# A change to a kernel

A Trainium2 kernel in raw Bass. Each change is traced through the code before it is run; then its result is given, and at the end why.

## The inputs

From the reference program:

~~~python
D_MODEL = 1024
BATCH = 1
SEQ = 256
DEPTH = 2
N_MIXERS = 2
N_A = (DEPTH + 1) // 2
N_B = DEPTH // 2
LRU_WIDTH = D_MODEL
N_LRU_BLOCKS = 4
LRU_BLOCK = LRU_WIDTH // N_LRU_BLOCKS
CONV_WIDTH = 4
LRU_C = 8.0
A_MIN = 0.9
A_MAX = 0.999
HEAD_DIM = 64
N_HEADS = D_MODEL // HEAD_DIM
Q_BLOCK = 128
D_FF = int(math.ceil(8 * D_MODEL / 3 / 256)) * 256
RMS_EPS = 1e-6
DEPTH_2 = 1
MOBA_HEADS = 8
MOBA_HEAD_DIM = 64
MOBA_WIDTH = MOBA_HEADS * MOBA_HEAD_DIM
MOBA_BLOCK = 256
MOBA_TOPK = 3
MOBA_QCHUNK = 128
HGRN_HEADS = 4
HGRN_KDIM = 128
HGRN_VDIM = 128
HGRN_WIDTH = HGRN_HEADS * HGRN_VDIM
HGRN_CHUNK = 64
LOG_DECAY_MASK = -1e4
EXP_CLIP = 30.0
REL_BUCKETS = 32
REL_MAX_DIST = 2048
PLE_DIM = 256
NEG_INF = -1e30
IN_COLS = (MOBA_WIDTH,) * 4 + (HGRN_HEADS * HGRN_KDIM,) * 2 + (HGRN_WIDTH,) * 2 + (D_MODEL,) * 2
IN_WIDTH = sum(IN_COLS)
_drawn_inputs = setup_inputs
def setup_inputs(seed=0):
    out = dict(first_inputs(seed))
    for name, value in second_inputs(seed + 1).items():
        if name != "x":
            out[name + "_2"] = value
    return out
def setup_inputs(seed=0):
    import zlib
    import numpy as np
    out = dict(_drawn_inputs(seed))
    spreads = {}
    factors = {'lru_gate_b': 8.0,
     'q_norm_gain_2': 8.0,
     'k_norm_gain_2': 8.0,
     'hgrn_out_gain_2': 4.085,
     'rel_bias_2': 5.824}
    for name, (base, spread) in spreads.items():
        noise = np.random.default_rng([zlib.crc32(name.encode()), seed]).standard_normal(out[name].shape)
        drawn = base * np.exp(spread * noise) if base else spread * noise
        out[name] = jnp.asarray(drawn.astype(out[name].dtype))
    for name, factor in factors.items():
        out[name] = (out[name] * factor).astype(out[name].dtype)
    return out
~~~

## The kernel

This version passes the check below. Parts that the changes do not touch are left out, as marked.

~~~python
import math
from contextlib import ExitStack
import concourse.bass as bass
from concourse import mybir
F32 = mybir.dt.float32
F32R = mybir.dt.float32r
U32 = mybir.dt.uint32
ALU = mybir.AluOpType
ACT = mybir.ActivationFunctionType
P = 128
S = 256
D = 1024
DT = D // P
FF = 2816
PAIR = 2 * S
CHUNK = 2048
HALF = CHUNK // 2
RAWS = 4
RING = 3
AHEAD = 2
WIDE = 512
NORMS = 6
EPS = 1e-6
# ... lines 24 to 32 left out
STAGES = {}
# ... lines 34 to 82 left out
def parts_done(c, n):
    return n if c == 0 else 2 * c + 2 + n
# ... lines 85 to 87 left out
MIX_WIDE = {4: (2, 0), 5: (2, 1), 10: (6, 0), 11: (6, 1)}
# ... lines 89 to 96 left out
def build(nc, t, out):
    ctx = ExitStack()
    with ctx:
        def sb(name, shape, dt=F32):
            return ctx.enter_context(nc.sbuf_tensor(name, shape, dt))
        def sem(name):
            return ctx.enter_context(nc.semaphore(name))
        raw = sb("raw", [P, RAWS, CHUNK])
        whi = sb("whi", [P, RING, CHUNK], F32R)
        wlo = sb("wlo", [P, RING, CHUNK], F32R)
# ... lines 107 to 110 left out
        xg = sb("xg", [P, 2, PAIR])
        sq = sb("sq", [P, D])
        rs = sb("rs", [P, PAIR])
        diag = sb("diag", [P, 2, P])
        stat = sb("stat", [P, NORMS * 10])
# ... lines 116 to 122 left out
        scaled = over("scaled", 41, [P, 2, D])
# ... lines 124 to 188 left out
        bias = over("bias", 54, [P, 8, S])
# ... lines 190 to 197 left out
        ple = over("ple", 42, [P, 2, D])
# ... lines 199 to 215 left out
        s_x = [sem(f"x_in{n}") for n in range(2)]
        s_ident, s_gain, s_par, s_const, s_p, s_relb = map(
            sem, ("ident_in", "gain_in", "par_in", "const_in", "p_in", "relb_in"))
        raw_full = [[sem(f"raw_full{n}_{half}") for half in range(2)] for n in range(RAWS)]
        hi_done, lo_dve = map(sem, ("hi_done", "lo_dve"))
        chunk_done = sem("chunk_done")
        banks_read = sem("banks_read")
        gain_t, gain_done, par_t, par_done, bkt_done, bkt_out, bias_in, p_t, p_hi, p_lo = map(
            sem, ("gain_t", "gain_done", "par_t", "par_done", "bkt_done", "bkt_out", "bias_in", "p_t", "p_hi",
                  "p_lo"))
        xt_mm, x_hi, x_lo, sq_ready, ms_ready, sd_ready, rt_ready, tok_ready, mean_ready, rs_ready, h2_ready = map(
            sem, ("xt_mm", "x_hi", "x_lo", "sq_ready", "ms_ready", "sd_ready", "rt_ready", "tok_ready",
                  "mean_ready", "rs_ready", "h2_ready"))
        bout_in, fgain_in, hg_ready = map(sem, ("bout_in", "fgain_in", "hg_ready"))
        sp_abs, tap_ready, rc_hi, rc_lo, sq_dve = map(
            sem, ("sp_abs", "tap_ready", "rc_hi", "rc_lo", "sq_dve"))
        first_t, first_hi, first_lo = map(sem, ("first_t", "first_hi", "first_lo"))
        w_first = [sem(f"w_first{n}") for n in range(4)]
# ... lines 234 to 240 stand in the diff
        xt_blocks, xt_pool, xt_act = map(sem, ("xt_blocks", "xt_pool", "xt_act"))
        sig_ready, gt_blocks, gt_turned, gt_moved, g_hi, g_lo, acc_mm, acc_read = map(
            sem, ("sig_ready", "gt_blocks", "gt_turned", "gt_moved", "g_hi", "g_lo", "acc_mm", "acc_read"))
        z_mm, z_read, l_ready, pos_ready, past_t, past_ready, wt_mm, wt_read, arg_ready, w_ready, pv_mm, o_hi, o_lo = map(
            sem, ("z_mm", "z_read", "l_ready", "pos_ready", "past_t", "past_ready", "wt_mm", "wt_read", "arg_ready",
                  "w_ready", "pv_mm", "o_hi", "o_lo"))
        msq, msq_hi, msq_lo, mss, msd, mn_ready, mean_in = map(
            sem, ("msq", "msq_hi", "msq_lo", "mss", "msd", "mn_ready", "mean_in"))
        sc_mm, sc_read, nm_ready, p_exp, p_ready, pt_mm, pt_read, mpv_mm, mpv_read = map(
            sem, ("sc_mm", "sc_read", "nm_ready", "p_exp", "p_ready", "pt_mm", "pt_read",
                  "mpv_mm", "mpv_read"))
        gate_sig, ya_ready, ya_hi, ya_lo = map(sem, ("gate_sig", "ya_ready", "ya_hi", "ya_lo"))
        f_in, f_ready, k_sig, lv_sub, lv_exp, lv_ready, lv_mm, lv_read, lv_zero = map(
            sem, ("f_in", "f_ready", "k_sig", "lv_sub", "lv_exp", "lv_ready", "lv_mm", "lv_read", "lv_zero"))
        yo_mm, yo_sq, yo_sq_lo, yo_mean, yo_sd, yo_read, yb_ready, yb_hi, yb_lo = map(
            sem, ("yo_mm", "yo_sq", "yo_sq_lo", "yo_mean", "yo_sd", "yo_read", "yb_ready", "yb_hi", "yb_lo"))
        mt_mm, m_ready, m_hi, m_lo, pg_mm, pg_sig, fin_ready, y_out = map(
            sem, ("mt_mm", "m_ready", "m_hi", "m_lo", "pg_mm", "pg_sig", "fin_ready", "y_out"))
        dve_own, act_own = sem("dve_own"), sem("act_own")
        w_in = t["lru_w_in"][0].rearrange("(k p) (c n) -> c p k n", p=P, n=S)
        w_gate = [t["lru_gate_w"][0][:, 2 * n:2 * n + 2].rearrange("g n (k p) d -> p g (n k) d", p=P)
                  for n in range(2)]
        w_lru_out = t["lru_w_out"][0].rearrange("(r k p) (c n) -> c r p k n", p=P, k=4, n=WIDE)
        w_ffn_in = t["ffn_w_in"].rearrange("l (r k p) (u q n) -> l q r u p k n", p=P, k=4, u=2, n=S)
        w_ffn_out = t["ffn_w_out"].rearrange("l (k p) (c n) -> l c p k n", p=P, n=WIDE)
        w_qkv = t["attn_w_qkv"][0].rearrange("(k p) (q c n) -> q c p k n", p=P, q=3, n=S)
        w_o = t["attn_w_o"][0].rearrange("(r k p) (c n) -> c r p k n", p=P, k=4, n=WIDE)
        w_mix_wide = t["w_in_2"][0].rearrange("(r k p) (c n) -> c r p k n", p=P, k=4, n=WIDE)
# ... lines 269 to 271 left out
        w_out2 = t["w_out_2"][0].rearrange("(r k p) (c n) -> c r p k n", p=P, k=4, n=WIDE)
        w_ple = t["w_ple_2"][0].rearrange("(k p) n -> p k n", p=P)
        w_pg = t["w_ple_gate_2"][0].rearrange("(r k p) (c n) -> c r p k n", p=P, k=4, n=WIDE)
        block = ctx.enter_context(nc.Block())
        @block.sync
        def _(sp):
            def tiles(c, n):
                return raw[:, c % RAWS, :].rearrange("p (k n) -> p k n", n=n)
            def load(c, dst, src):
                half = dst.shape[1] // 2
                for part in range(2):
                    if c >= RAWS:
                        sp.wait_ge(lo_dve, parts_done(c - RAWS, (part + 1) * parts(c - RAWS) // 2))
                    rows = slice(part * half, (part + 1) * half)
                    sp.dma_start(dst[:, rows], src[:, rows]).then_inc(raw_full[c % RAWS][part], 16)
            def stage(name, src, first=0, end=None):
                c0, n, _ = STAGES[name]
                for c in range(first, n if end is None else end):
                    load(c0 + c, tiles(c0 + c, src(c).shape[-1]), src(c))
# ... lines 291 to 296 stand in the diff
            def ffn(layer):
                c0 = STAGES[f"ffn_in{layer}"][0]
                for c in range(2 * FFN_PAIRS):
                    for part in range(2):
                        sp.wait_ge(lo_dve, parts_done(c0 + c - RAWS, part + 1))
                        rows = slice(2 * part, 2 * part + 2)
                        for u in range(2):
                            sp.dma_start(tiles(c0 + c, WIDE)[:, rows, u * S:(u + 1) * S],
                                         w_ffn_in[(layer, *IN_ORDER[c], u)][:, rows])\
                                .then_inc(raw_full[(c0 + c) % RAWS][part], 16)
                    if layer == 0 and c == 3:
                        sp.dma_start(const[:, P:CONST["bucket"]], t["consts"][:, P:CONST["bucket"]])\
                            .then_inc(s_const, 16)
                    if layer == 0 and 14 <= c < 21:
                        sp.wait_ge(s_const, 16)
                        m, first = LEVELS[c - 13], CONST["levels"] + (c - 13) * P
                        sp.dma_start(const[m:, first + P // 2:first + P], t["consts"][0:P - m, first:first + P // 2])\
                            .then_inc(s_turned, 16)
                    if layer == 0 and 6 <= c < 14:
                        sp.wait_ge(bkt_out, 16)
                        sp.dma_start(bias_skew[:, c - 6, :], bass.AP(bias_dram.tensor, (c - 6) * 384, [[0, P], [1, 384]]))\
                            .then_inc(bias_rows, 16)
                c0 = STAGES[f"ffn_out{layer}"][0]
                for c in range(FFN_PAIRS):
                    for part in range(2):
                        n, k = divmod(4 * c + 2 * part, 2 * FFN_PAIRS)
                        sp.wait_ge(lo_dve, parts_done(c0 + c - RAWS, part + 1))
                        sp.dma_start(tiles(c0 + c, WIDE)[:, 2 * part:2 * part + 2], w_ffn_out[layer, n][:, k:k + 2])\
                            .then_inc(raw_full[(c0 + c) % RAWS][part], 16)
            for a in range(2):
# ... lines 327 to 332 stand in the diff
                (0, "b_in", t["lru_b_in"][0].rearrange("(t p) -> t p", p=P)),
                (0, "conv_w", t["lru_conv_w"][0].rearrange("j (t p) -> (j t) p", p=P)),
                (0, "conv_b", t["lru_conv_b"][0].rearrange("(t p) -> t p", p=P)),
                (0, "gate_b", t["lru_gate_b"][0].rearrange("g (t p) -> (g t) p", p=P)),
                (1, "lam", t["lru_lambda"][0].rearrange("(t p) -> t p", p=P)),
# ... lines 338 to 341 left out
            for tile, name, src in rows:
                r0 = COL[name] - tile * N_A
                sp.dma_start(prow[r0:r0 + src.shape[0], tile, :], src).then_inc(s_par, 16)
            for name in ("q_gain", "k_gain"):
                r0 = COL[name] - N_A
# ... lines 347 to 353 stand in the diff
            sp.dma_start(xg[:, :, :].rearrange("p a n -> p (a n)"),
                         bass.AP(t["lru_b_out"].tensor, 0, [[0, P], [1, D]])).then_inc(bout_in, 16)
            gates("gates_a", 0)
            stage("branch_a", lambda c: w_in[0])
            gates("gates_b", 1)
            sp.dma_start(p_tok[:, :, :], t["p_2"][0, 0].rearrange("(a p) d -> p a d", p=P))\
                .then_inc(s_p, 16)
            stage("branch_b", lambda c: w_in[1 + c])
            stage("lru_out", lambda c: w_lru_out[OUT_ORDER[c]])
            ffn(0)
            stage("qkv", lambda c: w_qkv[c % 3, c // 3])
            stage("attn_out", lambda c: w_o[OUT_ORDER[c]])
            ffn(1)
            stage("mix_in", lambda c: w_mix_wide[MIX_WIDE[c]] if c in MIX_WIDE else w_mix[MIX_ORDER[c]])
            stage("up_a", lambda c: w_up["w_up_a_2"][c])
            stage("up_b", lambda c: w_up["w_up_b_2"][c])
            stage("out2", lambda c: w_out2[OUT_ORDER[c]])
            stage("ple", lambda c: w_ple)
            stage("ple_gate", lambda c: w_pg[c // 2, c % 2])
            out_v = out[0].rearrange("(a p) d -> p a d", p=P)
            for j in range(3):
                cols = slice(j // 2 * WIDE, (j // 2 + 1) * WIDE)
                sp.wait_ge(fin_ready, j + 1)
                sp.dma_start(out_v[:, j % 2, cols], h[:, j % 2, cols]).then_inc(y_out, 16)
            for half in range(2):
                cols = slice(WIDE + half * S, WIDE + (half + 1) * S)
                sp.wait_ge(fin_ready, 4 + half)
                sp.dma_start(out_v[:, 1, cols], h[:, 1, cols]).then_inc(y_out, 16)
            sp.wait_ge(y_out, 80)
        @block.tensor
        def _(pe):
            def chunk_ready(i, c):
# ... lines 386 to 392 stand in the diff
                nc.tensor.matmul(dst, wh, lo, start=False, stop=False, skip_group_check=shared)
                return nc.tensor.matmul(dst, wl, hi, start=False, stop=stop, skip_group_check=shared)
            def product_tok(dst, slot, w0, hi, lo, start, stop):
                wh, wl = whi[:, slot, w0:w0 + S], wlo[:, slot, w0:w0 + S]
                nc.tensor.matmul(dst, hi, wh, start=start, stop=False)
# ... lines 398 to 415 left out
            def columns_planes(c, b, between=None):
                for m in range(2):
                    dst = bank[(b + m) % 4]
                    pe.wait_ge(banks_read, b + m + 1)
                    for k in range(DT):
# ... lines 421 to 425 left out
                        nc.tensor.matmul(dst[:, :].rearrange("p (x n) -> p x n", x=2), whi[:, c % RING, w0:w0 + P],
                                         xboth[:, :, k, :], start=k == 0, stop=False, skip_group_check=True)
                        last = nc.tensor.matmul(dst[:, 0:S], wlo[:, c % RING, w0:w0 + P], xhi[:, k, :],
# ... lines 429 to 452 left out
            def product_wide(dst, slot, k, hi, lo, start, stop):
                wh, wl = (w[:, slot, k * WIDE:(k + 1) * WIDE] for w in (whi, wlo))
# ... lines 455 to 471 left out
            def transposes(xn, j, count=None):
                for a in range(2):
                    if count is not None:
                        pe.wait_ge(banks_read, count + a + 1)
                    for m in range(2):
                        f0 = (2 * j + m) * P
                        last = nc.tensor.transpose(bank[X_BANKS[j]][:, m * S + a * P:m * S + (a + 1) * P],
                                                   h[:, a, f0:f0 + P], ident)
                last.then_inc(xt_mm, 1)
            def factor_rows(k):
# ... lines 482 to 487 left out
                if k:
                    last = nc.tensor.matmul(bank[7][:, S:S + 2], cst("anti"), stat[:, 58:60], start=True, stop=True)
                last.then_inc(mean_ready, 1)
            def outputs_wide(name, hi, lo, ready, xn, between={}):
                c0, _, b0 = STAGES[name]
                def part(c, k0, k1):
# ... lines 494 to 513 left out
                part(0, 0, 2)
                part(0, 2, 4)
                part(1, 0, 2)
                part(1, 2, 4)
                part(2, 0, 2)
                part(3, 0, 1)
                part(3, 1, 2)
                part(2, 2, 4)
                part(3, 2, 3)
                transposes(xn, 0, b0 + 4)
                part(3, 3, 4)
# ... lines 525 to 528 left out
                transposes(xn, 3)
            def keep_clock(n):
                for _ in range(n):
                    nc.tensor.matmul(bank[5][:, 0:P], rs[:, 0:P], rs[:, 0:P], start=True, stop=True)
            def first_transposes(a):
                for j in range(4):
# ... lines 535 to 541 stand in the diff
                            last.then_inc(first_t, 1)
# ... lines 543 to 549 stand in the diff
            first_transposes(0)
            first_transposes(1)
            def parameters():
                pe.wait_ge(s_par, 16 * 14)
                nc.tensor.transpose(bank[6][:, 0:N_A], prow[0:N_A, 0, :], ident[0:N_A, 0:N_A])
                nc.tensor.transpose(bank[6][:, N_A:N_A + N_B], prow[0:N_B, 1, :], ident[0:N_B, 0:N_B])\
# ... lines 556 to 579 left out
            c0, _, b0 = STAGES["rec"]
# ... lines 581 to 593 left out
            c0, _, b0 = STAGES["branch_b"]
# ... lines 595 to 599 left out
            def ffn(layer):
                c0, _, b0 = STAGES[f"ffn_in{layer}"]
# ... lines 602 to 638 left out
            c0, _, b0 = STAGES["qkv"]
# ... lines 640 to 701 left out
            c0, _, b0 = STAGES["mix_in"]
# ... lines 703 to 781 left out
            for c in range(24):
                if c == 0:
                    first_two(c0, b0, 4)
                if c in MIX_WIDE:
                    half = MIX_WIDE[c][1]
# ... lines 787 to 811 left out
            c0, _, b0 = STAGES["up_a"]
# ... lines 813 to 820 left out
            def mixed_transposes(c):
                pe.wait_ge(m_ready, 2 * c + 2)
                for n in (2 * c, 2 * c + 1):
                    for m in range(2):
                        f0 = (2 * (n % 2) + m) * P
# ... lines 826 to 841 left out
            c0, _, b0 = STAGES["up_b"]
# ... lines 843 to 855 left out
            c0, _, b0 = STAGES["out2"]
            pe.wait_ge(yo_read, 1)
            outputs_wide("out2", mhi, mlo, m_lo, 5, {(1, 2): lambda: mixed_transposes(1)})
            c0p, _, b0p = STAGES["ple"]
# ... lines 860 to 869 left out
            c0, _, b0 = STAGES["ple_gate"]
# ... lines 871 to 880 left out
            def gate_half(c, half):
                dst = bank[4 + half][:, 0:S]
                for k in range(4):
                    kk = 4 * (c - 2) + k
                    xh, xl = xhi[:, kk, P:], xlo[:, kk, P:]
                    wh, wl = (w[:, (c0 + c) % RING, k * WIDE + half * S:k * WIDE + (half + 1) * S] for w in (whi, wlo))
# ... lines 887 to 890 left out
            for c in range(4):
                chunk_ready(None, c0 + c)
                for a in range(2):
                    if c % 2 == 0:
                        pe.wait_ge(banks_read, b0 + c + a + 1)
                    if c >= 2 and a == 1:
                        for half in range(2):
                            last = gate_half(c, half)
                            if c == 3 and half == 0:
                                last.then_inc(pg_mm, 1)
                        continue
                    last = gate_part(c, a, 0, 4)
                    if c % 2 and a == 0:
                        last.then_inc(pg_mm, 1)
# ... lines 905 to 910 stand in the diff
                nc.gpsimd.tensor_copy(bucket_bias[:, first:end], relb[:, b:b + 1].broadcast_to([8, end - first]))
            nc.gpsimd.tensor_copy(bucket_bias[:, S - 16:S], relb[:, 0:16][:, ::-1]).then_inc(bkt_done, 1)
            pool.wait_ge(hi_done, parts_done(6, 2))
            for c in (7, 8, 9):
                pool.wait_ge(chunk_done, c - RING + 5)
                for n in range(2):
                    part = slice(n * HALF, (n + 1) * HALF)
                    pool.wait_ge(raw_full[c % RAWS][n], landed(c))
                    nc.gpsimd.tensor_copy(whi[:, c % RING, part], raw[:, c % RAWS, part]).then_inc(hi_done, 1)
            def x_moves(xn, half):
                pool.wait_ge(xt_blocks, XT_BLOCKS[xn, half])
                for i in range(2):
                    rows = slice(32 * i, 32 * i + 32)
# ... lines 924 to 927 left out
            for layer in range(2):
                x_moves(1 + 2 * layer, 1)
                for q in range(FFN_PAIRS):
# ... lines 931 to 933 left out
                    for i in range(2):
                        rows = slice(32 * i, 32 * i + 32)
# ... lines 936 to 944 left out
        def _(act):
# ... lines 946 to 950 left out
            def split_part(c, n):
                width = CHUNK // parts(c)
                part = slice(n * width, (n + 1) * width)
                if c == 0:
                    act.wait_ge(w_first[n], 16)
                else:
                    act.wait_ge(raw_full[c % RAWS][n], landed(c))
                nc.scalar.activation(whi[:, c % RING, part], raw[:, c % RAWS, part], ACT.Copy).then_inc(hi_done, 1)
            def split(c):
                if c >= RING:
                    act.wait_ge(chunk_done, c - RING + 5)
                for n in range(parts(c)):
                    split_part(c, n)
# ... lines 964 to 973 left out
            def x_moves(xn, half):
                act.wait_ge(xt_blocks, XT_BLOCKS[xn, half])
                for i in range(2, 4):
                    rows = slice(32 * i, 32 * i + 32)
# ... lines 978 to 981 left out
            def norm_hi(xn, j):
# ... lines 983 to 999 left out
                for m in range(2):
                    if xn == j == 0 and m == 1:
                        act.wait_ge(chunk_done, 1)
                    ins = nc.scalar.activation(xhi[:, 2 * j + m, :], src[m][:, m * S:(m + 1) * S], ACT.Identity,
                                               scale=x_gain(xn, j, m))
# ... lines 1005 to 1007 left out
            def norm_square(n, c, src=h, done=None):
                done = 4 * n + 2 * c if done is None else done
                for a in range(2):
                    k = 10 * n + 2 * c + a
                    if done:
                        act.wait_ge(sq_ready, done + a - 1)
                    nc.scalar.activation(sq[:, a * WIDE:(a + 1) * WIDE], src[:, a, c * WIDE:(c + 1) * WIDE], ACT.Square,
                                         accum_out=stat[:, k:k + 1]).then_inc(sq_ready, 1)
            def norm_squares_two(c):
                norm_square(4, c, h, 16 + 4 * c)
# ... lines 1018 to 1024 stand in the diff
            act.dma_start(prow[0:16, 0, :], t["mix_norm"].rearrange("l (t p) -> (l t) p", p=P))\
# ... lines 1026 to 1042 stand in the diff
            for j in range(4):
                norm_hi(0, j)
                if j < 3:
# ... lines 1046 to 1051 stand in the diff
                link(nc.scalar.activation(sp_a, par[:, COL["lam"]:COL["lam"] + 8], ACT.Abs))
                link(nc.scalar.activation(sp_a, sp_a, ACT.Exp, scale=-1.0))
                nc.scalar.activation(lb_b, lb_a, ACT.Exp)
                nc.scalar.activation(sp_a, sp_a, ACT.Ln, bias=1.0).then_inc(sp_abs, 1)
            def last_tap(j):
                act.wait_ge(chunk_done, STAGES["rec"][0] + j + 5)
                for m in range(2):
                    f = 2 * j + m
                    tap = COL["conv_w"] + 3 * DT + f
                    ins = nc.scalar.activation(rc[:, j, m * S:(m + 1) * S], bank[j][:, m * S:(m + 1) * S],
                                               ACT.Identity, bias=conv_bias[:, f:f + 1],
                                               scale=par[:, tap:tap + 1])
                ins.then_inc(tap_ready, 1)
            def rec_hi(j):
                act.wait_ge(banks_read, STAGES["rec"][2] + j + 5)
                nc.scalar.activation(pair(rchi, j), rc[:, j, :], ACT.Copy).then_inc(rc_hi, 1)
            def gate_sigmoids(name, n0):
                for q in range(4):
# ... lines 1070 to 1074 left out
                    for m in range(2):
                        cols = slice(m * S, (m + 1) * S)
                        f = COL["gate_b"] + DT * (q // 2) + 2 * n + m
                        ins = nc.scalar.activation((rg, ig)[q // 2][:, n, cols], bank[4 + q][:, cols],
                                                   ACT.Sigmoid, bias=par[:, f:f + 1])
                    ins.then_inc(gate_read, 1)
            def gate_decay(n0):
                act.wait_ge(lru_const, 1)
                act.wait_ge(gate_read, 2 * n0 + 4)
                for f in range(2 * n0, 2 * n0 + 4):
                    cols = slice(f % 2 * S, (f % 2 + 1) * S)
                    nc.scalar.activation(av[:, f // 2, cols], rg[:, f // 2, cols], ACT.Exp,
                                         scale=nc8[:, f:f + 1]).then_inc(a_ready, 1)
                for f in range(2 * n0, 2 * n0 + 4):
                    cols = slice(f % 2 * S, (f % 2 + 1) * S)
                    if f == 2 * n0:
                        act.wait_ge(a_ready, 4 * n0 + 4)
                    nc.scalar.activation(rg[:, f // 2, cols], rg[:, f // 2, cols], ACT.Tanh,
                                         scale=hc8[:, f:f + 1]).then_inc(a_ready, 1)
            def gate_root(n0):
                act.wait_ge(a_ready, 4 * n0 + 8)
                for n in (n0, n0 + 1):
                    nc.scalar.activation(rg[:, n, :], rg[:, n, :], ACT.Sqrt).then_inc(mult_ready, 1)
            def branch_gelu(c, j):
                act.wait_ge(chunk_done, c + 5)
                for m in range(2):
                    cols = slice(m * S, (m + 1) * S)
                    f = COL["b_in"] + 2 * j + m
                    ins = nc.scalar.activation(gel[:, j, cols], bank[j][:, cols], ACT.Gelu_apprx_tanh,
                                               bias=par[:, f:f + 1])
# ... lines 1105 to 1137 left out
            act.wait_ge(hi_done, parts_done(9, 2))
# ... lines 1139 to 1153 left out
            c0, _, b0 = STAGES["lru_out"]
# ... lines 1155 to 1166 left out
            def ffn(layer):
                xn = 1 + 2 * layer
                c0, _, b0 = STAGES[f"ffn_in{layer}"]
                def sigmoids(q):
                    act.wait_ge(chunk_done, c0 + unit_end(q) + 5)
                    if q == 0:
                        act.wait_ge(rt_ready, xn + 1)
                    if q >= 2:
                        act.wait_ge(banks_read, b0 + 2 * (q - 2) + 1 + 5)
                    for a in range(2):
                        nc.scalar.activation(sg[:, q % 2, a, :], bank[unit_bank(b0, q, a)][:, 0:S], ACT.Silu,
                                             scale=stat[:, 10 * xn + 8 + a:10 * xn + 9 + a]).then_inc(sig_ready, 1)
                def gate_hi(q):
# ... lines 1180 to 1182 left out
                    for i in range(2, 4):
                        rows = slice(32 * i, 32 * i + 32)
# ... lines 1185 to 1223 left out
                            norm_square(2, 0)
                    if c == 8:
                        norm_hi(xn + 1, 0)
                        norm_hi(xn + 1, 1)
                act.wait_ge(acc_read, 4 * layer + 4)
                if layer:
# ... lines 1230 to 1236 stand in the diff
                else:
                    norm_square(2, 1)
                    norm_root(2)
                nc.scalar.preload_act_table_set("natural_log_exp_and_others")
                if not layer:
                    norm_hi(xn + 1, 2)
                    norm_hi(xn + 1, 3)
            ffn(0)
            c0, _, b0 = STAGES["qkv"]
# ... lines 1246 to 1253 left out
            def log_ends(g):
                link(nc.scalar.activation(whole(ee), whole(ee), ACT.Exp, scale=-1.0))
                for n in range(2):
                    part = ee[:, 2 * n:2 * n + 2, :].rearrange("p a n -> p (a n)")
                    nc.scalar.activation(part, part, ACT.Ln, bias=1.0).then_inc(l_ready, 1)
# ... lines 1259 to 1297 left out
            act.wait_ge(hi_done, parts_done(STAGES["attn_out"][0] + 2, 2))
# ... lines 1299 to 1305 left out
            act.dma_start(bias[:, :, :], src).then_inc(bias_in, 16)
            act.dma_start(fgain[:, :], bass.AP(t["final_norm"].tensor, 0, [[0, P], [1, D]])).then_inc(fgain_in, 16)
            c0, _, b0 = STAGES["attn_out"]
# ... lines 1309 to 1313 left out
            c0, _, b0 = STAGES["mix_in"]
            def sigmoid_to_tmp(c, src):
                act.wait_ge(banks_read, b0 + c + 5)
                nc.scalar.activation(xg[:, c % 2, :], src, ACT.Sigmoid).then_inc(gate_sig, 1)
            def head_square(kind):
                act.wait_ge(banks_read, b0 + 2 * kind + 2 + 4)
                src, dst = ((mq, e_even), (mk, qe))[kind]
                nc.scalar.activation(dst[:, :], whole(src), ACT.Square).then_inc(msq, 1)
                act.wait_ge(msq, kind + 1)
                nc.scalar.activation(square_hi[kind][:, :], dst[:, :], ACT.Copy).then_inc(msq_hi, 1)
            def head_root(kind):
# ... lines 1325 to 1330 left out
                nc.scalar.activation(dst[:, :], dst[:, :], ACT.Exp, scale=-0.5).then_inc(msd, 1)
            def moba_exp(g):
                act.wait_ge(nm_ready, g + 1)
                for n in range(4):
                    for m, (s0, s1) in enumerate(((0, S), (S, 384))):
                        col = 2 * n + m
                        ins = nc.scalar.activation(pp_[:, n, s0:s1], pp_[:, n, s0:s1], ACT.Exp,
                                                   bias=nmx[:, col:col + 1],
                                                   accum_out=sm[:, col:col + 1])
# ... lines 1340 to 1350 left out
            def decay_ln():
                for n in range(HGRN_HEADS):
                    nc.scalar.activation(lf_b[:, n * S:(n + 1) * S], lf_b[:, n * S:(n + 1) * S], ACT.Ln,
                                         scale=lbv[:, n:n + 1], bias=1.0)
                nc.scalar.activation(lf[:, :], lf[:, :], ACT.Ln, bias=1.0).then_inc(f_ready, 1)
            def level(j):
# ... lines 1357 to 1359 left out
                nc.scalar.activation(e[:, :], e[:, :], ACT.Exp, scale=-1.0).then_inc(lv_exp, 1)
# ... lines 1361 to 1366 left out
            for c in range(24):
# ... lines 1368 to 1384 left out
                if c == 10:
                    nc.scalar.activation(whole(kb), whole(fb), ACT.Sigmoid, scale=-1.0).then_inc(k_sig, 1)
# ... lines 1387 to 1408 left out
            for n in range(2):
                cols = slice(n * PAIR, (n + 1) * PAIR)
                nc.scalar.activation(e_even[:, cols], bank[4 + n][:, :], ACT.Square).then_inc(yo_sq, 1)
                nc.scalar.activation(out_sq_hi[:, cols], bank[4 + n][:, :], ACT.Square).then_inc(yo_sq, 1)
# ... lines 1413 to 1418 left out
            for n in range(2):
                cols = slice(n * PAIR, (n + 1) * PAIR)
                nc.scalar.activation(qe[:, cols], qe[:, cols], ACT.Exp, scale=-0.5).then_inc(yo_sd, 1)
# ... lines 1422 to 1426 left out
            c0, _, b0 = STAGES["out2"]
# ... lines 1428 to 1441 left out
            c0, _, b0 = STAGES["ple_gate"]
# ... lines 1443 to 1465 left out
        def _(dve):
# ... lines 1467 to 1473 left out
            def split_part(c, n):
                width = CHUNK // parts(c)
                part = slice(n * width, (n + 1) * width)
                dve.wait_ge(hi_done, parts_done(c, n + 1))
                nc.vector.tensor_tensor(wlo[:, c % RING, part], raw[:, c % RAWS, part],
                                        whi[:, c % RING, part].bitcast(F32), ALU.subtract).then_inc(lo_dve, 1)
# ... lines 1480 to 1491 left out
            def norm_lo(xn, j):
# ... lines 1493 to 1501 left out
                if xn == 5:
                    nc.vector.tensor_tensor(pair(xlo, j), src[0][:, :], pair(xhi, j).bitcast(F32),
                                            ALU.subtract).then_inc(x_lo, 1)
# ... lines 1505 to 1516 left out
            def norm_sum(n):
                dve.wait_ge(sq_ready, 4 * n + 4)
                k = 10 * n
                nc.vector.tensor_tensor(stat[:, k + 4:k + 6], stat[:, k:k + 2], stat[:, k + 2:k + 4], ALU.add)\
                    .then_inc(ms_ready, 1)
            def norm_factor(n):
                dve.wait_ge(sd_ready, n + 1)
                k = 10 * n
                nc.vector.reciprocal(stat[:, k + 8:k + 10], stat[:, k + 6:k + 8]).then_inc(rt_ready, 1)
                dve.wait_ge(rt_ready, n + 1)
            def tok(n, a):
                return stat[:, 10 * n + 8 + a:10 * n + 9 + a]
# ... lines 1529 to 1532 left out
            def factor_rows(k):
                dve.wait_ge(mean_ready, k + 1)
                nc.vector.tensor_scalar(rs[:, :].rearrange("p (o n) -> p o n", o=2),
                                        bank[7][:, 0:S].rearrange("p (o n) -> p o n", o=1)
                                        .broadcast_to([P, 2, S]), float(D), None, ALU.mult).then_inc(rs_ready, 1)
# ... lines 1538 to 1543 left out
            def residual(n, a, src, done):
                cols = slice(n * WIDE, (n + 1) * WIDE)
                nc.vector.tensor_tensor(h[:, a, cols], src[:, :], h[:, a, cols], ALU.add).then_inc(done, 1)
            def residual_wide(name, n):
                c0, _, b0 = STAGES[name]
# ... lines 1549 to 1551 left out
            def x_turn(xn, half):
                cols = slice(half * WIDE, (half + 1) * WIDE)
# ... lines 1554 to 1565 left out
            def evacuate_planes(c, b, dst, scale=None):
                dve.wait_ge(chunk_done, c + 5)
                for m in range(2):
                    ins = nc.vector.tensor_reduce(out=dst[:, m * S:(m + 1) * S], axis=mybir.AxisListType.X, op=ALU.add,
                                                  in_=bank[(b + m) % 4][:, :].rearrange("p (x n) -> p n x", x=2))
                link(ins)
                if scale:
                    ins = nc.vector.scalar_tensor_tensor(out=dst, in0=dst, scalar=scale, in1=rs[:, :], op0=ALU.mult,
                                                         op1=ALU.mult)
                else:
                    ins = nc.vector.tensor_tensor(dst, dst, rs[:, :], ALU.mult)
# ... lines 1577 to 1611 stand in the diff
            link(nc.vector.tensor_tensor(lb_a, par[:, COL["lb"]:COL["lb"] + 4],
                                         par[:, COL["lb"]:COL["lb"] + 4], ALU.subtract))
            b_rec = par[:, COL["b_in"] + DT:COL["b_in"] + 2 * DT]
            taps = [par[:, COL["conv_w"] + n * DT:COL["conv_w"] + (n + 1) * DT] for n in range(4)]
            link(nc.vector.tensor_tensor(conv_bias, taps[0], taps[1], ALU.add))
            for n, weights in ((2, taps[0]), (1, conv_bias)):
                nc.vector.scalar_tensor_tensor(out=edge[:, n, :], in0=weights, scalar=-1.0, in1=b_rec,
                                               op0=ALU.mult, op1=ALU.mult)
            link(nc.vector.tensor_tensor(sp_b, conv_bias, taps[2], ALU.add))
            nc.vector.scalar_tensor_tensor(out=edge[:, 0, :], in0=sp_b, scalar=-1.0, in1=b_rec,
                                           op0=ALU.mult, op1=ALU.mult)
            link(nc.vector.tensor_tensor(conv_bias, sp_b, taps[3], ALU.add))
            link(nc.vector.tensor_tensor(conv_bias, conv_bias, b_rec, ALU.mult))
            link(nc.vector.tensor_tensor(conv_bias, conv_bias, par[:, COL["conv_b"]:COL["conv_b"] + DT],
                                         ALU.add))
            nc.vector.tensor_scalar(q_gain, col("q_gain"), 0.125, None, ALU.mult).then_inc(par_done, 1)
            split(2)
            def lru_constants():
# ... lines 1630 to 1632 left out
                link(nc.vector.tensor_tensor(sp_b, sp_b, sp_a, ALU.add))
                nc.vector.tensor_scalar(hc8, sp_b, 0.5 * LRU_C, None, ALU.mult)
                nc.vector.tensor_scalar(nc8, sp_b, -LRU_C, None, ALU.mult).then_inc(lru_const, 1)
            def bound_constants():
                link(nc.vector.reciprocal(lb_a, lb_b))
                link(nc.vector.tensor_tensor(lb_a, lb_a, lb_b, ALU.mult))
                link(nc.vector.tensor_tensor(lbv, lb_a, lb_a, ALU.subtract))
                nc.vector.tensor_scalar(omlb, lbv, -1.0, 1.0, ALU.mult, ALU.add)
            def convolve(j):
                dve.wait_ge(chunk_done, STAGES["rec"][0] + j + 5)
                dve.wait_ge(tap_ready, j + 1)
                first = rc[:, j, :].rearrange("p (m n) -> p m n", m=2)[:, :, 0:3]
                before = [mark(nc.vector.tensor_tensor(
                    first, first, edge[:, :, 2 * j:2 * j + 2].rearrange("p t f -> p f t"), ALU.add))] * 2
                for tap in (2, 1, 0):
                    marks = []
                    for m in range(2):
# ... lines 1650 to 1653 left out
                        ins = nc.vector.scalar_tensor_tensor(
                            out=dst, in0=bank[j][:, m * S:(m + 1) * S - late], scalar=col("conv_w", tap * DT + f),
                            in1=dst, op0=ALU.mult, op1=ALU.add)
# ... lines 1657 to 1662 left out
            def conv_lo(j):
                dve.wait_ge(rc_hi, j + 1)
                nc.vector.tensor_tensor(pair(rclo, j), rc[:, j, :], pair(rchi, j).bitcast(F32),
                                        ALU.subtract).then_inc(rc_lo, 1)
# ... lines 1667 to 1673 left out
            def split_alone(c, *halves):
                dve.wait_ge(chunk_done, c - RING + 5)
                for n in halves or range(2):
                    part = slice(n * HALF, (n + 1) * HALF)
                    dve.wait_ge(raw_full[c % RAWS][n], landed(c))
                    nc.vector.tensor_copy(whi[:, c % RING, part], raw[:, c % RAWS, part]).then_inc(hi_done, 1)
# ... lines 1680 to 1691 left out
            def output_lo(n):
                dve.wait_ge(y_hi, n + 1)
                nc.vector.tensor_tensor(pair(ylo, n), rc[:, n, :], pair(yhi, n).bitcast(F32),
                                        ALU.subtract).then_inc(y_lo, 1)
# ... lines 1696 to 1740 left out
            nc.vector.tensor_tensor(whole(plo), bank[5][:, :], whole(phi).bitcast(F32),
                                    ALU.subtract).then_inc(p_lo, 1)
            def output_bias(a):
                dve.wait_ge(bout_in, 16)
                nc.vector.tensor_tensor(h[:, a, :], h[:, a, :], whole(xg), ALU.add).then_inc(bias_added, 1)
# ... lines 1746 to 1755 left out
            def ffn(layer):
                xn = 1 + 2 * layer
                c0, _, b0 = STAGES[f"ffn_in{layer}"]
# ... lines 1759 to 1777 left out
                def norm_sum_two():
                    dve.wait_ge(sq_ready, 24)
# ... lines 1780 to 1782 left out
                    nc.vector.scalar_tensor_tensor(out=stat[:, 54:56], in0=stat[:, 44:46], scalar=EPS,
                                                   in1=stat[:, 54:56], op0=ALU.mult, op1=ALU.add)\
                        .then_inc(ms_ready, 1)
# ... lines 1786 to 1788 left out
                    nc.vector.reciprocal(two[:, :, 8:10], two[:, :, 6:8]).then_inc(rt_ready, 1)
                    dve.wait_ge(rt_ready, 5)
                    factor_diagonal(5)
                def gate_lo(q):
                    dve.wait_ge(g_hi, FFN_PAIRS * layer + q + 1)
                    nc.vector.tensor_tensor(glo[:, q, :], turned[q % 2].rearrange("p m n -> p (m n)"), ghi[:, q, :].bitcast(F32),
                                            ALU.subtract).then_inc(g_lo, 1)
# ... lines 1796 to 1850 left out
            c0, _, b0 = STAGES["qkv"]
# ... lines 1852 to 1876 left out
            def outputs(g):
                dve.wait_ge(o_hi, g + 1)
                nc.vector.tensor_tensor(olo[:, g, :], bank[4][:, :], ohi[:, g, :].bitcast(F32),
                                        ALU.subtract).then_inc(o_lo, 1)
# ... lines 1881 to 1920 left out
            c0a, _, b0a = STAGES["attn_out"]
# ... lines 1922 to 1938 left out
            c0, _, b0 = STAGES["mix_in"]
# ... lines 1940 to 1952 left out
            def head_square_lo(kind):
                dve.wait_ge(msq_hi, kind + 1)
                nc.vector.tensor_tensor(square_lo[kind][:, :], (e_even, qe)[kind][:, :],
                                        square_hi[kind][:, :].bitcast(F32), ALU.subtract).then_inc(msq_lo, 1)
# ... lines 1957 to 2009 left out
            def level_start(j):
# ... lines 2011 to 2016 left out
                nc.vector.tensor_tensor(e[:, :].rearrange("p (b t) -> p b t", t=2 * m), v, mid,
                                        ALU.subtract).then_inc(lv_sub, 1)
            def level_factors(j):
# ... lines 2020 to 2023 left out
                if LEVELS[j] == P:
                    def half(x, a):
# ... lines 2026 to 2069 left out
            for c in range(24):
# ... lines 2071 to 2148 left out
                if c == 23:
                    for n in range(2):
                        dve.wait_ge(ya_ready, n + 1)
                        dve.wait_ge(ya_hi, n + 1)
                        nc.vector.tensor_tensor(pair(yalo, n), ya[:, n, :], pair(yahi, n).bitcast(F32),
                                                ALU.subtract).then_inc(ya_lo, 1)
# ... lines 2155 to 2157 left out
            for n in range(2):
                cols = slice(n * PAIR, (n + 1) * PAIR)
                dve.wait_ge(yo_sq, 2 * n + 2)
                nc.vector.tensor_tensor(out_sq_lo[:, cols], e_even[:, cols], out_sq_hi[:, cols].bitcast(F32),
                                        ALU.subtract).then_inc(yo_sq_lo, 1)
# ... lines 2163 to 2173 left out
            c0, _, b0 = STAGES["up_a"]
# ... lines 2175 to 2182 left out
            for n in range(2):
# ... lines 2184 to 2186 left out
                nc.vector.tensor_tensor(pair(yblo, n), ke[:, cols], pair(ybhi, n).bitcast(F32),
                                        ALU.subtract).then_inc(yb_lo, 1)
# ... lines 2189 to 2191 left out
            def mixed_lo(n):
                dve.wait_ge(m_hi, n + 1)
                nc.vector.tensor_tensor(pair(mlo, n), bank[4 + n][:, :], pair(mhi, n).bitcast(F32),
                                        ALU.subtract).then_inc(m_lo, 1)
            c0, _, b0 = STAGES["up_b"]
# ... lines 2197 to 2210 left out
            c0, _, b0 = STAGES["out2"]
# ... lines 2212 to 2221 left out
            c0, _, b0 = STAGES["ple"]
# ... lines 2223 to 2230 left out
            c0, _, b0 = STAGES["ple_gate"]
# ... lines 2232 to 2234 left out
            for n in range(2):
                cols = slice(n * WIDE, (n + 1) * WIDE)
                for a in range(2):
                    if n and a:
                        for half in range(2):
                            part = slice(half * S, (half + 1) * S)
                            cols = slice(WIDE + half * S, WIDE + (half + 1) * S)
                            dve.wait_ge(pg_sig, 4 + half)
# ... lines 2243 to 2297 left out
~~~

## The check

Each version is built for the chip and then run in the instruction-level simulator with its race detector on. The run must end, and the outputs must be finite and agree with the reference within bounds. A version can fail by a data race, a semaphore race, a deadlock, NaN or inf, wrong values, a read of memory that it has not written, or a refusal by the build. The simulator fills memory that was never written with NaN and refuses most reads of bytes that still belong to an earlier tile. The race detector takes semaphore waits and drains, with what follows from them, as order. Queue order serves between TensorE's matmuls and transposes, except in the row-tile case below; on another engine it does not order a compute instruction's write after an earlier compute instruction's read, whatever the distance. It also counts as data races, when nothing orders them, two engines on one PSUM bank and 32-partition quadrant, reads included; two matmuls from different row tiles of one tiling mode into one bank and quadrant; and two Pool instructions in which different Q7 cores both read or both write the same 16 partitions, the cores being counted from each operand's start partition. A wait on an engine's compute instruction covers its earlier compute instructions. Most reads of SBUF or PSUM bytes last written under another tensor's name are refused, padding included.

## Change 1, to the kernel above

~~~diff
--- before.py
+++ after.py
@@ -234,7 +234,8 @@
         bias_rows = sem("bias_rows")
         bias_added = sem("bias_added")
         warm_ready = sem("warm_ready")
-        sd_first, rt_first, x_scaled = map(sem, ("sd_first", "rt_first", "x_scaled"))
+        sd_first, lo_pool, rt_first, x_scaled, x_scaled_pool = map(
+            sem, ("sd_first", "lo_pool", "rt_first", "x_scaled", "x_scaled_pool"))
         s_turned, x_turned = map(sem, ("turned_masks_in", "x_turned"))
         lru_const, gate_mm, gate_read, a_ready, mult_ready, y_ready, y_hi, y_lo = map(
             sem, ("lru_const", "gate_mm", "gate_read", "a_ready", "mult_ready", "y_ready", "y_hi", "y_lo"))
@@ -291,6 +292,8 @@
             def gates(name, n):
                 c = STAGES[name][0]
                 for g in range(2):
+                    if c == RAWS:
+                        sp.wait_ge(lo_pool, g + 1)
                     sp.wait_ge(lo_dve, parts_done(c - RAWS, (g + 1) * parts(c - RAWS) // 2))
                     sp.dma_start(raw[:, c % RAWS, g * HALF:(g + 1) * HALF].rearrange("p (k n) -> p k n", n=S),
                                  w_gate[n][:, g]).then_inc(raw_full[c % RAWS][g], 16)
@@ -327,6 +330,7 @@
                 sp.dma_start(h[:, a, :], t["x"][0, a * P:(a + 1) * P, :]).then_inc(s_x[a], 16)
             for n in range(4):
                 sp.dma_start(tiles(0, S)[:, 2 * n:2 * n + 2, :], w_in[4][:, 2 * n:2 * n + 2, :]).then_inc(w_first[n], 16)
+            stage("rec", lambda c: w_in[4 + c], 1, 2)
             rows = (
                 (0, "ffn_norm", t["ffn_norm"].rearrange("l (t p) -> (l t) p", p=P)),
                 (0, "final_norm", t["final_norm"].rearrange("(t p) -> t p", p=P)),
@@ -347,7 +351,6 @@
                 for half in range(2):
                     sp.dma_start(prow[r0:r0 + 1, 1, 64 * half:64 * half + 64],
                                   t[name[0] + "_norm_gain_2"]).then_inc(s_par, 16)
-            stage("rec", lambda c: w_in[4 + c], 1, 2)
             sp.dma_start(relb, t["rel_bias_2"].rearrange("b h -> h b"), allow_slow_non_contiguous=True).then_inc(s_relb, 16)
             stage("rec", lambda c: w_in[4 + c], 2)
             sp.wait_ge(sq_dve, 1)
@@ -386,7 +389,10 @@
                 part_ready(c, parts(c))
             def part_ready(c, n):
                 pe.wait_ge(hi_done, parts_done(c, n))
-                pe.wait_ge(lo_dve, parts_done(c, n))
+                if c:
+                    pe.wait_ge(lo_dve, parts_done(c, n))
+                else:
+                    pe.wait_ge(lo_dve if n % 2 else lo_pool, (n + 1) // 2)
             def product(dst, slot, w0, hi, lo, start, stop, shared=False):
                 wh, wl = whi[:, slot, w0:w0 + P], wlo[:, slot, w0:w0 + P]
                 nc.tensor.matmul(dst, wh, hi, start=start, stop=False, skip_group_check=shared)
@@ -535,7 +541,10 @@
                     for m in range(2):
                         f0 = (2 * j + m) * P
                         if f0 % WIDE == 0:
-                            pe.wait_ge(x_scaled, 2 * a + f0 // WIDE + 1)
+                            if a and f0:
+                                pe.wait_ge(x_scaled_pool, 1)
+                            else:
+                                pe.wait_ge(x_scaled, 2 * a + f0 // WIDE + 1)
                         last = nc.tensor.transpose(bank[FIRST_BANKS[j][m]][:, m * S + a * P:m * S + (a + 1) * P],
                                                    scaled[:, a, f0:f0 + P], ident)
                         if a and j == 0 and m == 0:
@@ -543,7 +552,7 @@
                     if a:
                         last.then_inc(chunk_done, 1)
             pe.wait_ge(warm_ready, 1)
-            keep_clock(13)
+            keep_clock(12)
             pe.wait_ge(s_ident, 16)
             pe.wait_ge(s_gain, 16)
             nc.tensor.transpose(bank[4][:, 0:16], prow[0:16, 0, :], ident[0:16, 0:16]).then_inc(gain_t, 1)
@@ -905,6 +914,14 @@
                 last.then_inc(chunk_done, 1)
         @block.gpsimd
         def _(pool):
+            pool.wait_ge(rt_ready, 1)
+            nc.gpsimd.tensor_scalar(scaled[:, 1, WIDE:], h[:, 1, WIDE:], stat[:, 9:10], None, ALU.mult)\
+                .then_inc(x_scaled_pool, 1)
+            for n in (1, 3):
+                part = slice(n * S * 2, (n + 1) * S * 2)
+                pool.wait_ge(hi_done, n + 1)
+                nc.gpsimd.tensor_tensor(wlo[:, 0, part], raw[:, 0, part], whi[:, 0, part].bitcast(F32),
+                                        ALU.subtract).then_inc(lo_pool, 1)
             pool.wait_ge(s_relb, 16)
             nc.gpsimd.memset(bucket_bias[:, S:], MASKED)
             for b, first, end in bucket_runs():
@@ -1018,7 +1035,7 @@
                 act.wait_ge(hg_ready, 2 * c + 2)
                 norm_square(5, c, hg, 18 + 4 * c)
             def norm_root(n):
-                act.wait_ge(ms_ready, n + 1)
+                act.wait_ge(ms_ready, n)
                 nc.scalar.activation(stat[:, 10 * n + 6:10 * n + 8], stat[:, 10 * n + 4:10 * n + 6], ACT.Sqrt,
                                      scale=1.0 / D, bias=eps).then_inc(sd_ready, 1)
             act.dma_start(const[:, 0:P], t["consts"][:, 0:P]).then_inc(s_ident, 16)
@@ -1026,17 +1043,15 @@
                 .then_inc(s_gain, 16)
             nc.scalar.preload_act_table_set("sqrt_and_others")
             act.wait_ge(s_x[0], 16)
-            nc.scalar.activation(sq[:, 0:WIDE], h[:, 0, 0:WIDE], ACT.Square, accum_out=stat[:, 0:1]).then_inc(sq_ready, 1)
-            act.wait_ge(ms_ready, 1)
+            nc.scalar.activation(sq[:, 0:WIDE], h[:, 0, 0:WIDE], ACT.Square,
+                                 scale=1.0 / math.sqrt(D), accum_out=stat[:, 0:1]).then_inc(sq_ready, 1)
             act.wait_ge(sq_dve, 1)
-            nc.scalar.activation(stat[:, 6:7], stat[:, 2:3], ACT.Sqrt, scale=1.0 / D, bias=stat[:, 4:5])\
+            act.wait_ge(sq_ready, 1)
+            nc.scalar.activation(stat[:, 6:7], stat[:, 2:3], ACT.Sqrt, scale=1.0 / D, bias=stat[:, 0:1])\
                 .then_inc(sd_first, 1)
             act.wait_ge(s_x[1], 16)
-            act.wait_ge(sq_ready, 1)
             nc.scalar.activation(sq[:, :], h[:, 1, :], ACT.Square, accum_out=stat[:, 1:2]).then_inc(sq_ready, 1)
             act.wait_ge(sq_ready, 2)
-            act.sem_inc(sq_ready, 1)
-            act.sem_inc(sq_ready, 1)
             nc.scalar.activation(stat[:, 7:8], stat[:, 1:2], ACT.Sqrt, scale=1.0 / D, bias=eps).then_inc(sd_ready, 1)
             split_part(0, 0)
             act.wait_ge(gain_done, 1)
@@ -1046,6 +1061,8 @@
                     split_part(0, j + 1)
             split(1)
             split(2)
+            act.sem_inc(sq_ready, 1)
+            act.sem_inc(sq_ready, 1)
             act.wait_ge(par_done, 1)
             def decay_constants():
                 nc.scalar.preload_act_table_set("natural_log_exp_and_others")
@@ -1230,7 +1247,7 @@
                     norm_squares_two(1)
                     norm_hi(xn + 1, 2)
                     norm_hi(xn + 1, 3)
-                    act.wait_ge(ms_ready, 5)
+                    act.wait_ge(ms_ready, 4)
                     two = stat[:, 40:60].rearrange("p (n x) -> p n x", x=10)
                     nc.scalar.activation(two[:, :, 6:8], two[:, :, 4:6], ACT.Sqrt, scale=1.0 / D)\
                         .then_inc(sd_ready, 1)
@@ -1577,35 +1594,36 @@
                 ins.then_inc(banks_read, 2)
             def read(b):
                 dve.wait_ge(banks_read, b + 5)
-            def scale_tokens(a):
-                for half in range(2):
+            def scale_tokens(a, halves):
+                for half in range(halves):
                     cols = slice(half * WIDE, (half + 1) * WIDE)
                     nc.vector.tensor_scalar(scaled[:, a, cols], h[:, a, cols], tok(0, a), None, ALU.mult).then_inc(x_scaled, 1)
             nc.vector.memset(eps, EPS)
             nc.vector.memset(rs[:, 0:P], 1.0).then_inc(warm_ready, 1)
             dve.wait_ge(s_x[0], 16)
-            nc.vector.tensor_tensor_reduce(out=xg[:, 0, :], in0=h[:, 0, WIDE:], in1=h[:, 0, WIDE:], scale=1.0, scalar=0.0,
+            nc.vector.tensor_tensor_reduce(out=xg[:, 0, :], in0=h[:, 0, WIDE:], in1=h[:, 0, WIDE:], scale=1.0, scalar=D * EPS,
                                            op0=ALU.mult, op1=ALU.add, accum_out=stat[:, 2:3]).then_inc(sq_dve, 1)
-            dve.wait_ge(sq_ready, 1)
-            nc.vector.tensor_scalar(stat[:, 4:5], stat[:, 0:1], 1.0 / D, EPS, ALU.mult, ALU.add).then_inc(ms_ready, 1)
             dve.wait_ge(sd_first, 1)
             nc.vector.reciprocal(stat[:, 8:9], stat[:, 6:7]).then_inc(rt_first, 1)
             dve.wait_ge(rt_first, 1)
-            scale_tokens(0)
+            scale_tokens(0, 2)
             dve.wait_ge(gain_t, 1)
             nc.vector.tensor_copy(par[:, 0:16], bank[4][:, 0:16]).then_inc(gain_done, 1)
             dve.wait_ge(sd_ready, 1)
             nc.vector.reciprocal(stat[:, 9:10], stat[:, 7:8]).then_inc(rt_ready, 1)
             dve.wait_ge(rt_ready, 1)
-            scale_tokens(1)
+            scale_tokens(1, 1)
             split_part(0, 0)
             dve.wait_ge(gain_done, 1)
             for j in range(4):
                 norm_lo(0, j)
-                if j < 3:
-                    split_part(0, j + 1)
+                if j == 1:
+                    split_part(0, 2)
                 dve.wait_ge(x_lo, j + 1)
                 dve.sem_inc(banks_read, 1)
+            dve.wait_ge(lo_pool, 2)
+            for _ in range(2):
+                dve.sem_inc(lo_dve, 1)
             split(1)
             dve.wait_ge(par_t, 1)
             link(nc.vector.tensor_copy(par[:, 16:], bank[6][:, 16:N_A + N_B]))
~~~

### Trace

1. The diff, in order.
- Semaphores: `lo_pool` and `x_scaled_pool` are new.
- SP `gates`: for `c == RAWS`, an extra wait on `lo_pool`.
- SP: the load of chunk 1 moves ahead of the `prow` rows.
- PE `part_ready`: chunk 0 waits on `lo_dve` or `lo_pool` by parity.
- PE `first_transposes`: the second half of token tile 1 waits on `x_scaled_pool`.
- PE: `keep_clock(13)` becomes 12.
- Pool: one scale into `scaled[:, 1, WIDE:]`, then two subtractions into `wlo[:, 0, ...]`.
- ACT: `norm_root` waits `ms_ready` at `n`; the first Square is scaled; the Sqrt bias becomes `stat[:, 0:1]`; the `sq_ready` increments move after `split(2)`; a later wait of 5 becomes 4.
- DVE: `scale_tokens` takes a count; the reduce seed is `D * EPS`; the `stat[:, 4:5]` instruction goes; parts 1 and 3 of chunk 0 go; two `sem_inc(lo_dve, 1)` come.

2. Semaphore space. The printed lists come to roughly 150 names, and the Trainium skill's overview gives 256 per NeuronCore. Two more fit.

3. Slices on Pool. For n = 1, `slice(n * S * 2, (n + 1) * S * 2)` is 512:1024; for n = 3 it is 1536:2048. With 4 parts in chunk 0 (`parts_done` gives n for c = 0 and 2c+2+n after), `split_part` has width 2048/4 = 512. DVE takes n = 0 (0:512) and n = 2 (1024:1536). The four slices cover `wlo` slot 0 once each. Operands are SBUF only, so the ban on PSUM for GpSimd is not touched. Each has 128 partitions from partition 0, so each Q7 core keeps its own 16 partitions.

4. Inputs of those subtractions. `pool.wait_ge(hi_done, n + 1)` waits 2 and 4. ACT makes `hi_done` 1 from `split_part(0, 0)`, then 2, 3, 4 from `split_part(0, j + 1)`, each after `act.wait_ge(w_first[n], 16)`. So raw and whi of the part are both written. Closed.

5. Does PE wait on the right count? `(n + 1) // 2`: n=1 gives `lo_dve` 1, n=2 `lo_pool` 1, n=3 `lo_dve` 2, n=4 `lo_pool` 2. DVE's first increment is part 0 and its second is part 2; Pool's are parts 1 and 3. Matches. A bare `chunk_ready(0)` would wait on `lo_pool` 2 and not on DVE. How PE enters chunk 0 stands in lines left out; four `w_first` loads and four parts point to a wait per part.

6. Could a `sem_inc(lo_dve, 1)` run on the sequencer before `split_part(0, 2)` has completed, so that `lo_dve >= 2` is met too early? DVE issues `split_part(0, 2)` at j = 1. At j = 2 it issues `norm_lo(0, 2)` and then waits `x_lo` 3, an increment of a later DVE instruction, which covers the split. Only after j = 3 and `dve.wait_ge(lo_pool, 2)` come the increments 3 and 4. Ordered; no ambiguous count. `split(1)` then gives 5 and 6, and `parts_done(1, 1)` = 5 agrees.

7. Reuse of raw slot 0. Chunks run rec 0 to 3, gates_a 4, branch_a 5, gates_b 6, branch_b 7 to 9 (the Pool loop `for c in (7, 8, 9)` fits), so `c == RAWS` is gates_a. g = 0 overwrites columns 0:1024, parts 0 and 1: `lo_pool` 1 and `lo_dve` 2 cover part 1 and parts 0 and 2. g = 1: `lo_pool` 2 and `lo_dve` 4 cover the rest. ACT's reads precede through `hi_done`.

8. Reuse of `wlo` slot 0 by chunk 3. ACT's `split(3)` would wait `chunk_done` 5, after PE finished chunk 0, and DVE waits `hi_done` after that. DVE has itself waited `lo_pool` 2, so Pool's writes are ordered as well.

9. Pool's scale. `pool.wait_ge(rt_ready, 1)` follows the reciprocal into `stat[:, 9:10]`, which follows `sd_ready`, which ACT issued after `s_x[1]`. So h tile 1 and the scalar are present by transitive order. PE: DVE gives `x_scaled` 1, 2 from `scale_tokens(0, 2)` and 3 from `scale_tokens(1, 1)`. PE waits 1 and 2 for a = 0, 3 for a = 1 and f0 = 0, and `x_scaled_pool` 1 for f0 = 512. No wait of 4 remains. Later writes to h and to what overlays `scaled` follow PE's transposes, hence Pool's access.

10. Does dropping `x_scaled` 4 lose an order on bank 4, which DVE reads for `par[:, 0:16]`? That copy precedes `scale_tokens(1, 1)`, and every a = 1 transpose follows the wait for 3. Nothing is lost.

11. Lost waits on `hi_done` in DVE. Removing parts 1 and 3 drops waits of 2 and 4. `norm_lo` takes its own inputs from `norm_hi`; its wait is in lines left out and is unchanged, as is the use of `x_lo`. The wait on `lo_pool` 2 implies `hi_done` 4. PSUM reads on ACT of a later j had no wait on DVE in these lines either way, so the removed waits were not what separated them.

12. Statistics for tile 0. ACT puts sum(h²)/D of the first half in `stat[:, 0:1]`. DVE's reduce with `scalar=D * EPS` as the starting value gives sum + D·EPS for the second half. `Sqrt(stat2 / D + stat0)` is the square root of mean square plus EPS: correct, provided the scalar is the seed, which its former value 0.0 with an add fits. ACT waits `sq_dve` 1 and its own `sq_ready` 1 before reading both.

13. Who now guarantees `eps` for tile 1? The `ms_ready` wait is gone, but `sq_dve` 1 comes from a DVE instruction after `memset(eps, EPS)` and covers it. The second Square overwrites `sq[:, 0:WIDE]` after the wait on `sq_ready` 1.

14. `ms_ready` counts. Norm 0 gives none now. Norms 1, 2, 3 give 1, 2, 3, and `norm_sum_two` gives 4. `norm_root(n)` waits n, and the joint wait is 4. Consistent. The reciprocal counts on `sd_ready` and `rt_ready` are unchanged.

15. `sq_ready`. Squares give 1 and 2; ACT waits 2 before the Sqrt; the two increments after `split(2)` make 4. `norm_square(1, 0)` waits 4 + a − 1, that is 3 and 4, long afterwards on the same engine; `norm_sum(1)` waits 8. Totals unchanged.

16. Cycles. Pool waits on `rt_ready` and `hi_done`. ACT's `norm_hi` needs PE's transposes, which need Pool's scale, issued before Pool's wait on `hi_done`. DVE's wait on `lo_pool` needs `hi_done` 4, which ACT reaches from `norm_hi(0, 2)` without `split(1)` on DVE. No loop. Pool's bucket work starts later but nothing above awaits it.

17. SP order and `keep_clock(12)`. Chunk 1 loads into raw slot 1 with no wait, as c < RAWS; its semaphore is its own. The warm-up products go to bank 5 with one fewer; no count depends on them.

18. Weighing. The riskiest new access is Pool's reading of raw slot 0 against the gates_a load, closed by `sp.wait_ge(lo_pool, g + 1)`; next is the padding of `lo_dve`, closed by the `x_lo` waits and `dve.wait_ge(lo_pool, 2)`. What stays unseen is PE's entry into chunk 0. A pass is expected.

Verdict before the run: it passes the check (chance of passing: 87 in 100).

### Result

The version passed the check. It also gave the right result on a Trainium2 chip.

## Why change 1 passed

A near version failed with a data race:

~~~text
RaceCondition: Single-core race (core 0)
WRITE(raw) without proper synchronization with prior op READ(raw) which is Pool instruction #7, but this WRITE is only synchronized with Pool instructions through #4. The current op is SDMA packets on HWDGE queue of SP (qSPDynamicHW) engines 0,1,2,3,4,5,6,7,8,9,10,11,12,13,14,15 (#28 on engine 0).
Prior Instruction I-5930 :  PL TensorTensor wait:S[hi_done]>=2 out=[dt.float32r@wlo_set+512:[[6144, 128], [1, 512]]] in=[dt.float32@raw_set+512:[[8192, 128], [1, 512]], dt.float32@whi_set+512:[[6144, 128], [1, 512]]] op=AluOpType.subtract  update:S[lo_pool]++1
[cut]
~~~

From that version to this one:

~~~diff
--- before.py
+++ after.py
@@ -283,6 +283,4 @@
                 for part in range(2):
                     if c >= RAWS:
-                        if c == RAWS:
-                            sp.wait_ge(lo_pool, part + 1)
                         sp.wait_ge(lo_dve, parts_done(c - RAWS, (part + 1) * parts(c - RAWS) // 2))
                     rows = slice(part * half, (part + 1) * half)
@@ -295,4 +293,6 @@
                 c = STAGES[name][0]
                 for g in range(2):
+                    if c == RAWS:
+                        sp.wait_ge(lo_pool, g + 1)
                     sp.wait_ge(lo_dve, parts_done(c - RAWS, (g + 1) * parts(c - RAWS) // 2))
                     sp.dma_start(raw[:, c % RAWS, g * HALF:(g + 1) * HALF].rearrange("p (k n) -> p k n", n=S),
~~~

The change hands half of chunk 0's subtraction to Pool, so raw slot 0 gets a new reader. The next load into that slot is chunk 4, and it is issued by `gates`, as the near version's message shows by racing there. Its old wait, `lo_dve`, counted only DVE's parts and now says nothing by itself about Pool's part 1. The line that keeps it right is `sp.wait_ge(lo_pool, g + 1)` under `if c == RAWS:`. For g = 0 it waits for Pool's part 1 (columns 512:1024) before columns 0:1024 are overwritten; for g = 1 `lo_dve` 4, padded after `dve.wait_ge(lo_pool, 2)`, would also cover part 3.

The near version had the same wait inside `load`, as `if c == RAWS:`, where chunk 4 does not pass. Its message names the pair: the earlier read is the Pool TensorTensor with `wait:S[hi_done]>=2`, reading `raw_set+512`, against a write by the SP queue's DMA, ordered with Pool only "through #4" while the read is Pool instruction #7. The rule comes from the code and the message: a DMA that reuses a buffer must be ordered, by waits or explicit drains and what follows from them, after the reads of every engine that reads it. The simulator and the chip run both passed.

The trace in hindsight. Step 7 decided it: gates_a is chunk 4, and `lo_pool` 1 covers part 1 before the g = 0 load. Step 18 named that same access as the riskiest, and the near version failed exactly there. Step 7's chunk order rested partly on inference from the Pool loop, since `STAGES` is left out; the message is consistent with it. Step 5 left PE's entry into chunk 0 to unseen lines, and step 11 left `norm_lo`'s wait there; the pass settles both for the checker. Step 12 guessed the reduce's `scalar` to be the seed; right values on both runs are consistent with that but do not show it.

To carry over. When part of a buffer's reading moves to another engine, find the code path that issues the next load into that slot and check that it is ordered, by its own wait or through another engine's, after the new reader's reads as well as the old one's.
